# A change to a kernel

A Trainium2 kernel in Tile. Each change is traced through the code before it is run; then its result is given, and at the end why.

## The inputs

From the reference program:

~~~python
D_MODEL = 1024
BATCH = 1
SEQ = 512
DEPTH = 1
MIX_WIDTH = D_MODEL
NSA_WIDTH = MIX_WIDTH // 2
NSA_HEAD_DIM = 64
NSA_HEADS = NSA_WIDTH // NSA_HEAD_DIM
NSA_KV_HEADS = 2
NSA_GROUP = NSA_HEADS // NSA_KV_HEADS
NSA_KV_WIDTH = NSA_KV_HEADS * NSA_HEAD_DIM
CMP_STRIDE = 16
CMP_BLOCK = 2 * CMP_STRIDE
CMP_HIDDEN = 4 * NSA_HEAD_DIM
SEL_BLOCK = 64
N_SELECT = 16
WINDOW = 512
Q_BLOCK = 128
FORCED_SCORE = 1.0e4
MLSTM_WIDTH = MIX_WIDTH - NSA_WIDTH
MLSTM_HEADS = 4
MLSTM_V_DIM = MLSTM_WIDTH // MLSTM_HEADS
MLSTM_QK_DIM = MLSTM_V_DIM // 2
MLSTM_QK_WIDTH = MLSTM_HEADS * MLSTM_QK_DIM
MLSTM_CHUNK = 64
CONV_WIDTH = 4
REL_BUCKETS = 32
REL_MAX_DISTANCE = 128
MEM_TOKENS = 256
XATTN_HEADS = 4
XATTN_HEAD_DIM = D_MODEL // XATTN_HEADS
D_FF = -(-8 * D_MODEL // (3 * 256)) * 256
NORM_EPS = 1e-6
NEG_INF = -1.0e30
IN_WIDTH = sum(IN_SIZES)
IN_OFFSETS = tuple(int(o) for o in np.cumsum(IN_SIZES)[:-1])
kernel_name = 'hymba_nsa_mlstm_hybrid_layer'
~~~

The reference program's inputs, by name, type and shape:

~~~text
x: float32 [1, 512, 1024]
mem: float32 [1, 256, 1024]
rel_bias: float32 [8, 32]
mix_norm_pre: float32 [1, 1024]
w_in: float32 [1, 1024, 2848]
cmp_pos_k: float32 [1, 32, 64]
cmp_pos_v: float32 [1, 32, 64]
cmp_w1_k: float32 [1, 2048, 256]
cmp_w2_k: float32 [1, 256, 64]
cmp_w1_v: float32 [1, 2048, 256]
cmp_w2_v: float32 [1, 256, 64]
conv_w: float32 [1, 4, 512]
conv_b: float32 [1, 512]
mlstm_gate_bias: float32 [1, 2, 4]
mlstm_norm: float32 [1, 512]
w_out: float32 [1, 1024, 1024]
mix_norm_post: float32 [1, 1024]
xattn_norm_pre: float32 [1, 1024]
mem_norm: float32 [1, 1024]
w_xq: float32 [1, 1024, 1024]
w_xkv: float32 [1, 1024, 2048]
w_xo: float32 [1, 1024, 1024]
xattn_norm_post: float32 [1, 1024]
ffn_norm_pre: float32 [1, 1024]
w_gate_up: float32 [1, 1024, 5632]
w_down: float32 [1, 2816, 1024]
ffn_norm_post: float32 [1, 1024]
~~~

## The kernel

This version passes the check below. Parts that the changes do not touch are left out, as marked.

~~~python
import math
from contextlib import ExitStack
import concourse.bass as bass
import concourse.tile as tile
from concourse import mybir
from concourse._compat import with_exitstack
F32 = mybir.dt.float32
F32R = mybir.dt.float32r
AF = mybir.ActivationFunctionType
OP = mybir.AluOpType
AX = mybir.AxisListType
P = 128
S = 512
D = 1024
NT = S // P
KT = D // P
HD = 64
NH = 8
M = 256
FF = 2816
EPS = 1e-6
BIG = 1.0e30
DBG = None
# ... lines 24 to 40 left out
def hybrid_layer(ctx, tc, a, out):
    nc = tc.nc
    ENT = ctx.enter_context
    cst = ENT(tc.tile_pool(name="cst", bufs=1))
    rp = ENT(tc.tile_pool(name="rp", bufs=2))
    wp = ENT(tc.tile_pool(name="wp", bufs=4))
    tp = ENT(tc.tile_pool(name="tp", bufs=4))
    sl = ENT(tc.tile_pool(name="sl", bufs=6))
    yp = ENT(tc.tile_pool(name="yp", bufs=16))
    gp = ENT(tc.tile_pool(name="gp", bufs=24))
    sm = ENT(tc.tile_pool(name="sm", bufs=1))
    dr = ENT(tc.tile_pool(name="dr", bufs=1, space=bass.MemoryType.DRAM))
    psum = tc.tile_pool(name="psA", bufs=1, space=bass.MemoryType.PSUM, reuse_waits="tile")
    ps = psum.__enter__()
    BUFS = {"sc": 3, "tr": 2, "pv": 1, "d": 2}
    POOLPRE = False
    XP = 400
    AP = 400
    MP = 400
    x, mem = a["x"][0], a["mem"][0]
    def dbg(name, ap):
        if DBG is not None:
            DBG(nc, name, ap)
    def bank(tag, name=None):
        return ps.tile([P, 512], F32, tag=tag, name=name or "bk_" + tag, bufs=BUFS[tag])
    def slot(shape, dt=F32, name="slot"):
        return sl.tile(shape, dt, tag="S", name=name)
    def gran(shape=(P, 512), dt=F32, name="gran"):
        return gp.tile(list(shape), dt, tag="G", name=name)
    def ygran(shape=(P, 512), dt=F32, name="y"):
        return yp.tile(list(shape), dt, tag="Y", name=name)
    def sgran(shape=(P, 512), dt=F32, name="s"):
        return gp.tile(list(shape), dt, tag="s", name=name, bufs=7)
    def w4(shape, dt=F32, name="w4"):
        return wp.tile(shape, dt, tag="W", name=name)
    def x4(shape, dt=F32, name="x4"):
        return tp.tile(shape, dt, tag="T", name=name)
    def rawt(shape, name="raw"):
        return rp.tile(shape, F32, tag="raw", name=name)
    def small(shape, name, bufs=2):
        return sm.tile(shape, F32, tag=name, name=name, bufs=bufs)
    def split(hi, lo, src, eng=None, scale=None):
        if scale is None:
            nc.scalar.activation(hi, src, AF.Copy)
            (eng or nc.vector).tensor_tensor(lo, src, hi.bitcast(F32), op=OP.subtract)
        else:
            nc.scalar.activation(hi, src, AF.Copy, scale=scale)
            nc.vector.scalar_tensor_tensor(lo, src, scale, hi.bitcast(F32), op0=OP.mult, op1=OP.subtract)
    def kview(w):
        return w.rearrange("(k p) c -> p k c", p=P)
    w_in = a["w_in"][0]
    wv = kview(w_in)
    cc = cst.tile([P, 257], F32, name="cc")
    nc.scalar.dma_start(cc[:, 0:128], a["consts"][:, 0:128])
    ident, cmask, rowmask = cc[:, 0:128], cc[:, 128:256], cc[:, 256:257]
    mhalf = cst.tile([P, 8], F32, name="mhalf")
    nc.vector.memset(mhalf, -0.5)
    def gain_bc(ap):
        g = [sgran(name="gain") for _ in range(2)]
        for n in range(2):
            nc.scalar.dma_start(g[n], ap[:, 512 * n:512 * n + 512].to_broadcast([P, 512]))
        return g
    class Big:
        def __init__(self, name="hT"):
            self.h = [slot([P, 4, 512], F32R, name=name + "h") for _ in range(2)]
            self.l = [slot([P, 4, 512], F32R, name=name + "l") for _ in range(2)]
        def hi(self, k, c0=0, c1=512):
            return self.h[k // 4][:, k % 4, c0:c1]
        def lo(self, k, c0=0, c1=512):
            return self.l[k // 4][:, k % 4, c0:c1]
        def store(self, g, c0, c1, src):
            split(self.h[g][:, :, c0:c1], self.l[g][:, :, c0:c1], src)
    class Fine:
        def __init__(self, name, n=512, take=None):
            self.name, self.n, self.t, self.take = name, n, {}, take or gran
        def get(self, k):
            if k not in self.t:
                if self.n == 512:
                    self.t[k] = tuple(self.take((P, 512), F32R, name=self.name + q) for q in "hl")
                else:
                    g = gran((P, 2, self.n), F32R, name=self.name)
                    self.t[k] = (g[:, 0, :], g[:, 1, :])
            return self.t[k]
        def hi(self, k, c0=0, c1=None):
            return self.get(k)[0][:, c0:c1 or self.n]
        def lo(self, k, c0=0, c1=None):
            return self.get(k)[1][:, c0:c1 or self.n]
    def rstd_of(ss, n, scale=None):
        e = small([P, n], "rs_e", 4)
        if scale is None:
            nc.vector.tensor_scalar(e, ss, EPS, None, op0=OP.add)
        else:
            nc.vector.tensor_scalar(e, ss, scale, EPS, op0=OP.mult, op1=OP.add)
        r = small([P, n], "rs_r", 4)
        nc.gpsimd.tensor_tensor(r, e, mhalf[:, 0:n], op=OP.pow)
        return r
    def prenorm(xi, i, gain, H, tag="tr"):
        ss = small([P, 1], "ss", 4)
        xn = x4([P, D], name="xn")
        nc.scalar.activation(xn, xi, AF.Square, scale=1.0 / 32.0, accum_out=ss)
        r = rstd_of(ss, 1)
        for g in range(2):
            c = slice(512 * g, 512 * g + 512)
            eng = nc.gpsimd if g == 1 and POOLPRE else nc.vector
            eng.scalar_tensor_tensor(xn[:, c], xi[:, c], r, gain[g], op0=OP.mult, op1=OP.mult)
            b = bank(tag, "bk_pn")
            for k in range(4):
                kk = 4 * g + k
                nc.tensor.transpose(b[:, 128 * k:128 * k + 128], xn[:, 128 * kk:128 * kk + 128], ident)
            b3 = b.rearrange("p (k t) -> p k t", k=4)
            H.store(g, 128 * i, 128 * i + 128, b3)
    def square_sum(ss, src, junk):
        nc.scalar.activation(junk, src, AF.Square, scale=1.0 / 32.0, accum_out=ss)
    def post_first(b, gain):
        t = gran(name="yo")
        ss = small([P, 1], "ss0", 4)
        square_sum(ss, b, t)
        nc.vector.tensor_scalar(ss, ss, EPS, None, op0=OP.add)
        nc.vector.tensor_tensor(t, b, gain[0], op=OP.mult)
        return t, ss
    def post_second(first, b, gain, xi, xo):
        t0, ss0 = first
        t1 = gran(name="yo")
        junk = x4([P, 512], name="pn")
        ss = small([P, 1], "ss1", 4)
        square_sum(ss, b, junk)
        nc.vector.tensor_tensor(t1, b, gain[1], op=OP.mult)
        e = small([P, 1], "rs_e", 4)
        nc.gpsimd.tensor_tensor(e, ss, ss0, op=OP.add)
        r = small([P, 1], "rs_r", 4)
        nc.gpsimd.tensor_tensor(r, e, mhalf[:, 0:1], op=OP.pow)
        for n, t in enumerate((t0, t1)):
            c = slice(512 * n, 512 * n + 512)
            nc.vector.scalar_tensor_tensor(xo[:, c], t, r, xi[:, c], op0=OP.mult, op1=OP.add)
    def mm3(o, wh, wl, xh, xl, start, stop):
        nc.tensor.matmul(o, lhsT=wl, rhs=xh, start=start, stop=False)
        nc.tensor.matmul(o, lhsT=wh, rhs=xl, start=False, stop=False)
        nc.tensor.matmul(o, lhsT=wh, rhs=xh, start=False, stop=stop)
    def dense_T(*args, **kw):
        for _ in dense_tiles(*args, **kw):
            pass
    def dense_tiles(w, c0, nt, X, evac, n=512, tag="d", eng=None):
        raw = rawt([P, KT, 128 * nt])
        if isinstance(c0, int):
            nc.sync.dma_start(raw, kview(w)[:, :, c0:c0 + 128 * nt])
        else:
            for j, c in enumerate(c0):
                nc.sync.dma_start(raw[:, :, 128 * j:128 * j + 128], kview(w)[:, :, c:c + 128])
        for j in range(nt):
            hi, lo = w4([P, KT, P], F32R, name="whi"), w4([P, KT, P], F32R, name="wlo")
            split(hi, lo, raw[:, :, 128 * j:128 * j + 128], eng)
            b = bank(tag, "bk_dT")
            for k in range(KT):
                mm3(b[:, 0:n], hi[:, k], lo[:, k], X.hi(k), X.lo(k), k == 0, k == KT - 1)
            evac(j, b)
            yield
    def dense_N(*args, **kw):
        for _ in dense_steps(*args, **kw):
            pass
    def dense_steps(w, c0, X, nt, evac, tag="d"):
        banks = [bank(tag, "bk_dN") for _ in range(nt)]
        for g in range(2):
            raw = rawt([P, 4, 512])
            nc.sync.dma_start(raw, kview(w)[:, 4 * g:4 * g + 4, c0:c0 + 512])
            for q in range(2):
                hi, lo = w4([P, 2, 512], F32R, name="whi"), w4([P, 2, 512], F32R, name="wlo")
                split(hi, lo, raw[:, 2 * q:2 * q + 2, :])
                if 2 * g + q:
# ... lines 209 to 213 left out
                        mm3(banks[i], X.hi(kk, *t), X.lo(kk, *t), hi[:, k], lo[:, k], kk == 0, kk == KT - 1)
        for i in range(nt):
            evac(i, banks[i])
    def hold(w, c0):
        W = []
        for g in range(2):
            raw = rawt([P, 4, 512])
            nc.sync.dma_start(raw, kview(w)[:, 4 * g:4 * g + 4, c0:c0 + 512])
            for k in range(4):
                W.append((gran((P, 512), F32R, name="whi"), gran((P, 512), F32R, name="wlo")))
                split(*W[-1], raw[:, k, :])
        return W
    def dense_R(W, X, nt, evac, tag="d"):
        for i in range(nt):
            b = bank(tag, "bk_dR")
            t = (128 * i, 128 * i + 128)
            for k in range(KT):
                mm3(b, X.hi(k, *t), X.lo(k, *t), *W[k], k == 0, k == KT - 1)
            evac(i, b)
    H = Big()
    g_row = sgran((1, 2, 256), name="g_row")
    g_row2 = sgran((1, 2, 256), name="g_row")
    ones = cst.tile([1, P], F32, name="ones")
    nc.vector.memset(ones, 1.0)
    g_in = []
    for n, g in enumerate((g_row, g_row2)):
        nc.scalar.dma_start(g.rearrange("o a b -> o (a b)"), a["mix_norm_pre"][:, 512 * n:512 * n + 512])
        b = bank("tr", "bk_g")
        nc.tensor.matmul(b, lhsT=ones, rhs=g.rearrange("o a b -> o (a b)"), start=True, stop=True)
        t = sgran(name="gain")
        nc.vector.tensor_copy(t, b)
        g_in.append(t)
    gb = cst.tile([P, 8], F32, name="gb")
    nc.scalar.dma_start(gb, a["mlstm_gate_bias"][0].rearrange("(o i) h -> o (i h)", o=1).to_broadcast([P, 8]))
    gt_all = cst.tile([P, NT, 24], F32, name="gt_all")
    gl = cst.tile([P, NT, 8], F32, name="gl")
    vst = [gran((P, 4, P), F32R, name="vst") for _ in range(NT)]
    mvx = []
    wa, wm = [], []
    xin = [None] * NT
    def load_x(i):
        if i % 2 == 0:
            xin[i] = slot([P, 2, D], name="xin")
            xin[i + 1] = xin[i][:, 1, :]
            xin[i] = xin[i][:, 0, :]
        nc.sync.dma_start(xin[i], x[128 * i:128 * i + 128, :])
    def load_a(g):
        raw = rawt([P, 4, 288])
        k = slice(4 * g, 4 * g + 4)
        nc.sync.dma_start(raw[:, :, 0:128], wv[:, k, 896:1024])
        nc.sync.dma_start(raw[:, :, 128:280], wv[:, k, 1152:1304])
        nc.sync.dma_start(raw[:, :, 280:288], wv[:, k, 2328:2336])
        for k in range(4):
            hi, lo = gran((P, 288), F32R, name="wah"), gran((P, 288), F32R, name="wal")
            split(hi, lo, raw[:, k, :])
            wa.append((hi, lo))
    def load_m(g):
        raw = rawt([P, 4, 512])
        nc.sync.dma_start(raw, wv[:, 4 * g:4 * g + 4, 1816:2328])
        for k in range(4):
            hi, lo = ygran((P, 512), F32R, name="wmh"), ygran((P, 512), F32R, name="wml")
            split(hi, lo, raw[:, k, :])
            wm.append((hi, lo))
    load_x(0)
    load_a(0)
# ... lines 279 to 286 left out
    rbT = cst.tile([33, NH], F32, name="rbT")
    nc.vector.memset(rbT, 1.0)
    with nc.allow_non_contiguous_dma(reason="256 numbers"):
        nc.scalar.dma_start(rbT[0:32, :], a["rel_bias"].rearrange("h b -> b h"))
    fb = w4([8, 384], name="fb")
# ... lines 292 to 294 left out
    fd = dr.tile([P, NH, 384], F32, name="fd")
# ... lines 296 to 299 left out
    def load_bias(h):
        nB[h] = ygran(name="nB")
        nc.sync.dma_start(nB[h][:, 256:512], bass.AP(tensor=fd.tensor, offset=fd.offset + 127 + 384 * h,
                                                       ap=[[NH * 384 - 1, P], [1, 256]]))
        nc.gpsimd.tensor_copy(nB[h][:, 0:256], nB[h][:, 256:257].to_broadcast([P, 256]))
    for i in range(NT):
        prenorm(xin[i], i, g_in, H)
    nc.scalar.dma_start(cc[:, 128:257], a["consts"][:, 128:257])
    for i in range(NT):
# ... lines 309 to 319 left out
        if i % 2 == 0:
            mvx.append(slot([P, 2, 4, 258], F32R, name="mvx"))
            nc.gpsimd.memset(mvx[-1][:, :, :, 256:258].bitcast(F32), 1.0)
        m = mvx[-1][:, i % 2]
        split(m[:, :, 0:128], m[:, :, 128:256], b.rearrange("p (h d) -> p h d", h=4))
# ... lines 325 to 332 left out
    nc.scalar.activation(e_, e_, AF.Exp, scale=-1.0)
    nc.vector.tensor_scalar(z_, e_, 2.0, None, op0=OP.add)
    nc.vector.reciprocal(z_, z_)
    nc.vector.tensor_tensor(z_, e_, z_, op=OP.mult)
    nc.vector.tensor_tensor(z2, z_, z_, op=OP.mult)
    nc.vector.tensor_scalar(p_, z2, 1.0 / 17.0, None, op0=OP.mult)
    for c in range(7, 0, -1):
        nc.vector.scalar_tensor_tensor(p_, p_, 1.0 / (2 * c + 1), z2, op0=OP.add, op1=OP.mult)
    nc.vector.scalar_tensor_tensor(p_, p_, 1.0, z_, op0=OP.add, op1=OP.mult)
    nc.vector.tensor_scalar(e_, f_, 0.0, None, op0=OP.min)
    nc.vector.scalar_tensor_tensor(f_, p_, -2.0, e_, op0=OP.mult, op1=OP.add)
    ir, lr, mr, br_ = (gran((4, 512), name="rows") for c in range(4))
    for c, dst in ((0, ir), (4, lr)):
        b = bank("tr", "bk_rows")
# ... lines 347 to 359 left out
    rd = dr.tile([4, 512], F32, name="rd")
# ... lines 361 to 364 left out
    ub = cst.tile([P, 14, 4], F32, name="ub")
    bu = bank("tr", "bk_bu")
    gap = small([4, NT, NT], "gap", 1)
    for j in range(NT):
        for i in range(j, NT):
# ... lines 370 to 372 left out
            if i > j:
                if i == j + 1:
                    nc.vector.tensor_copy(gap[:, j, i:i + 1], tot[:, j:j + 1])
                else:
                    nc.vector.tensor_tensor(gap[:, j, i:i + 1], gap[:, j, i - 1:i], tot[:, i - 1:i], op=OP.add)
                t = small([4, P], "ug")
                nc.vector.tensor_scalar(t, src, gap[:, j, i:i + 1], None, op0=OP.add)
                src = t
            nc.tensor.transpose(bu[:, c:c + 4], src, ident[0:4, 0:4])
# ... lines 382 to 384 left out
    pcT = cst.tile([P, NT, P], F32, name="pcT")
    def compressed(kv, i):
# ... lines 387 to 394 left out
        pc = small([P, n, 32], "pc")
        nc.gpsimd.memset(pc, 0.0)
        x0 = 384 - 128 * i + 31
        for h in range(n):
# ... lines 399 to 404 left out
        sc = small([P, n, 1], "sc")
        nc.vector.tensor_reduce(sc, v, axis=AX.X, op=OP.add)
# ... lines 407 to 409 left out
        if i == 0:
            nc.vector.tensor_scalar(cf, cf, rowmask, None, op0=OP.mult)
        nc.vector.tensor_tensor(v, v, cf.to_broadcast([P, n, nv]), op=OP.mult)
        b = bank("tr", "bk_pcT")
        nc.tensor.transpose(b[:, 0:128], pc.rearrange("p h c -> p (h c)"), ident)
        nc.scalar.activation(pcT[:, i], b[:, 0:128], AF.Copy)
    cw = cst.tile([P, 4, 4], F32, name="cw")
    cb = cst.tile([P, 4], F32, name="cb")
    hn = cst.tile([P, 4], F32, name="hn")
    with nc.allow_non_contiguous_dma(reason="a few numbers per channel"):
        for c in range(4):
            nc.scalar.dma_start(cw[:, c, :], a["conv_w"][0][:, 128 * c:128 * c + 128].rearrange("w p -> p w"))
        nc.scalar.dma_start(cb, a["conv_b"][0].rearrange("(c p) -> p c", p=P))
        nc.scalar.dma_start(hn, a["mlstm_norm"][0].rearrange("(c p) -> p c", p=P))
    nc.vector.tensor_scalar(hn, hn, 0.5, None, op0=OP.mult)
    zc, sg = {}, {}
    def ev_conv(base):
        def f(j, b):
            c = base + j
            u = gran(name="u")
            y = zc[c] = gran(name="zc")
            nc.scalar.activation(u, b, AF.Copy)
            nc.vector.tensor_scalar(y, u, cw[:, c, 3:4], cb[:, c:c + 1], op0=OP.mult, op1=OP.add)
            for w in range(3):
                d = 3 - w
                nc.vector.scalar_tensor_tensor(y[:, d:512], u[:, 0:512 - d], cw[:, c, w:w + 1], y[:, d:512],
                                               op0=OP.mult, op1=OP.add)
            nc.scalar.activation(u, y, AF.Tanh, scale=0.5)
            nc.vector.scalar_tensor_tensor(y, u, 1.0, y, op0=OP.add, op1=OP.mult)
        return f
    def ev_mo(base):
        def f(j, b):
            c = base + j
            sg[c] = gran(name="sg")
            nc.scalar.activation(sg[c], b, AF.Tanh, scale=0.5)
            nc.vector.tensor_scalar(sg[c], sg[c], 1.0, hn[:, c:c + 1], op0=OP.add, op1=OP.mult)
        return f
    t0s, wid = [0, 128, 256, 256], [512, 384, 256, 256]
    km, ym = {}, {}
    def mlstm_scores(h):
        o = h % 2
        qm = gran((P, 512), F32R, name="qm")
        r = slice(64 * o, 64 * o + 64)
        kA = gran((P, 512), F32R, name="kmA")
        stack_q(zc[h // 2][r], qm, 64 * o, 0.5)
        dup(kA, zc[2 + h // 2][r], 0.0625)
        if o == 0:
            km["B"] = gran((P, 512), F32R, name="kmB")
        kB = km["B"]
        nc.vector.scalar_tensor_tensor(kB[r], zc[2 + h // 2][r], 0.0625, kA[r].bitcast(F32), op0=OP.mult, op1=OP.subtract)
        rb = gran(name="rb")
        nc.scalar.dma_start(rb, rd[h:h + 1, :].to_broadcast([P, 512]))
        dg = gran((P, NT, P), name="dg")
        nc.gpsimd.tensor_tensor(dg, rb.rearrange("p (i t) -> p i t", i=NT),
                                cmask.rearrange("p (o t) -> p o t", o=1).to_broadcast([P, NT, P]), op=OP.add)
        sT = []
        for j in range(NT):
            b = bank("sc", "bk_ms")
            n = wid[j]
            c = slice(128 * j, 128 * j + 128)
            nc.tensor.matmul(b[:, 0:n], lhsT=kA[:, c], rhs=qm[:, t0s[j]:512], start=True, stop=False)
            nc.tensor.matmul(b[:, 0:n], lhsT=kB[r, c], rhs=qm[r, t0s[j]:512], start=False, stop=True)
            W = sgran(name="W")
            if j == 3:
                nc.gpsimd.memset(W[:, 0:128], 0.0)
            for i in range(j, NT):
                src = dg[:, j, :] if i == j else rb[:, 128 * i:128 * i + 128]
                c = 128 * i - t0s[j]
                nc.scalar.activation(W[:, c:c + 128], src, AF.Exp, bias=ub[:, idx[i, j], h:h + 1])
            nc.vector.tensor_tensor(W[:, 0:n], W[:, 0:n], b[:, 0:n], op=OP.mult)
            if n > 256:
                hl = [ygran((P, 512), F32R, name="s" + q)[:, 0:n] for q in "hl"]
            else:
                hl = ygran((P, 2, 256), F32R, name="sT")
                hl = [hl[:, q, :] for q in range(2)]
            split(*hl, W[:, 0:n], nc.gpsimd)
            sT.append(hl)
        return sT
    def mlstm_out(h, sT):
        hnat = gran((P, NT, P), name="hnat")
        ss = small([P, NT], "mss")
        for i in range(NT):
            b = bank("tr", "bk_mn")
            for j in range(i + 1):
                c = 128 * i - t0s[j]
                for q in range(2):
                    nc.tensor.matmul(b[:, 0:258], lhsT=sT[j][q][:, c:c + 128], rhs=mvx[j // 2][:, j % 2, h, :],
                                     start=j == 0 and q == 0, stop=j == i and q == 1)
            dn = small([P, 1], "dn", 4)
            nc.vector.scalar_tensor_tensor(dn, b[:, 256:257], -1.0, ub[:, 10 + i, h:h + 1], op0=OP.mult, op1=OP.max)
            nc.vector.tensor_tensor(dn, b[:, 256:257], dn, op=OP.max)
            nc.vector.reciprocal(dn, dn)
            t1 = small([P, P], "mt1")
            nc.scalar.activation(t1, b[:, 128:256], AF.Copy, scale=dn)
            nc.vector.scalar_tensor_tensor(hnat[:, i, :], b[:, 0:128], dn, t1, op0=OP.mult, op1=OP.add)
            nc.scalar.activation(t1, hnat[:, i, :], AF.Square, accum_out=ss[:, i:i + 1])
        r = rstd_of(ss, NT, 1.0 / 128.0)
        b = bank("pv", "bk_mt")
        for i in range(NT):
            nc.vector.tensor_scalar(hnat[:, i, :], hnat[:, i, :], r[:, i:i + 1], None, op0=OP.mult)
            nc.tensor.transpose(b[:, 128 * i:128 * i + 128], hnat[:, i, :], ident)
        ym[h] = gran(name="ym")
        nc.vector.tensor_tensor(ym[h], b, sg[h], op=OP.mult)
    posT = {}
    for n in ("k", "v"):
        pt = small([16, P], "pt", 1)
        nc.scalar.dma_start(pt, a["cmp_pos_" + n][0].rearrange("(j r) d -> j (r d)", r=2))
        b = bank("tr", "bk_pos")
        nc.tensor.transpose(b[:, 0:16], pt, ident[0:16, 0:16])
        posT[n] = cst.tile([P, 16], F32, name="posT" + n)
        nc.vector.tensor_copy(posT[n], b[:, 0:16])
    Xb = {}
    def ev_kcvc(j, b):
        n = "kv"[j]
        Xb[n] = [gran((P, 8, 64), name="Xb") for _ in range(2)]
        for X in Xb[n]:
            nc.gpsimd.memset(X, 0.0)
        for kv in range(2):
            for r in range(2):
# ... lines 529 to 535 left out
    def dup(A, src, s=1.0):
        for r in (0, 64):
            nc.scalar.activation(A[r:r + 64], src, AF.Copy, scale=s)
    def stack_q(src, dst, hi, scale):
        lo = 64 - hi
        nc.scalar.activation(dst[hi:hi + 64], src, AF.Copy, scale=scale)
        nc.vector.scalar_tensor_tensor(dst[lo:lo + 64], src, scale, dst[hi:hi + 64].bitcast(F32),
                                       op0=OP.mult, op1=OP.subtract)
    kst = {}
    def ev_k(br):
        def f(j, b):
            A = [ygran((P, 512), F32R, name="kA") for kv in range(2)]
            B = ygran((P, 512), F32R, name="kB")
            for kv in range(2):
                dup(A[kv], b[64 * kv:64 * kv + 64, :])
            for kv in range(2):
                r = slice(64 * kv, 64 * kv + 64)
                nc.vector.tensor_tensor(B[r], b[r, :], A[kv][r].bitcast(F32), op=OP.subtract)
            kst[br] = (A, B)
        return f
    qst = {}
    def ev_q(base):
        def f(j, b):
            for o in range(2):
                t = gran((P, 512), F32R, name="qst")
                h = base + 2 * j + o
                stack_q(b[64 * o:64 * o + 64, :], t, 64 * (h // 4), -0.125)
                qst[h] = t
        return f
    kcmp = cst.tile([P, 64], F32, name="kcmp")
    vz = cst.tile([P, 2, 4, 64], F32, name="vz")
    nc.gpsimd.memset(vz, 0.0)
    hb, w1r = {}, {}
    def comp_load(n, g):
        w1r[n, g] = [ygran((P, 2, 256), name="w1") for _ in range(4)]
        for q in range(4):
            k = 8 * g + 2 * q
            nc.sync.dma_start(w1r[n, g][q], kview(a["cmp_w1_" + n][0])[:, k:k + 2, :])
    def comp_mm(n, g):
        if g == 0:
            hb[n] = [bank("sc", "bk_hb") for _ in range(2)]
        for k in range(8):
            kk = 8 * g + k
            for c in range(2):
                nc.tensor.matmul(hb[n][c][:, 0:64], lhsT=w1r[n, g][k // 2][:, k % 2, 128 * c:128 * c + 128], rhs=Xb[n][g][:, k, :],
                                 start=kk == 0, stop=kk == 15)
    def comp_out(n):
        hid = small([P, 2, 64], "hid", 1)
        th = small([P, 2, 64], "th", 1)
        for c in range(2):
            nc.scalar.activation(th[:, c, :], hb[n][c][:, 0:64], AF.Tanh, scale=0.5)
            nc.vector.scalar_tensor_tensor(hid[:, c, :], th[:, c, :], 1.0, hb[n][c][:, 0:64], op0=OP.add, op1=OP.mult)
        w2 = small([P, 2, 2, 64], "w2")
        for q in range(2 if n == "k" else 1):
            nc.scalar.dma_start(w2[:, :, q, :], a["cmp_w2_" + n][0].rearrange("(c p) d -> p c d", p=P))
        b = bank("pv", "bk_cmp")
        if n == "k":
            for c in range(2):
                nc.tensor.matmul(b[:, 0:64], lhsT=w2[:, c].rearrange("p q d -> p (q d)"), rhs=hid[:, c, :],
                                 start=c == 0, stop=c == 1)
            nc.scalar.activation(kcmp, b[:, 0:64], AF.Copy, scale=0.5)
        else:
            hid4 = gran((P, 4, P), name="hid4")
            nc.vector.tensor_copy(hid4.rearrange("p v (g b) -> p v g b", g=4),
                                  hid.rearrange("p c (v o b) -> p (c v) o b", v=2, o=1).to_broadcast([P, 4, 4, 32]))
            for kv in range(2):
                for c in range(2):
                    nc.tensor.matmul(b[:, 64 * kv:64 * kv + 64], lhsT=hid4[:, 2 * c + kv, :],
                                     rhs=w2[:, c, 0, :], start=c == 0, stop=c == 1)
                for g in range(4):
                    nc.scalar.activation(vz[32 * g:32 * g + 32, kv, g, :], b[32 * g:32 * g + 32, 64 * kv:64 * kv + 64],
                                         AF.Copy, scale=0.5)
    class Mem:
        def __init__(self):
            self.t = [[gran((P, 2, M), F32R, name="mem" + q) for q in "hl"] for _ in range(4)]
        def hi(self, k, c0=0, c1=M):
            return self.t[k // 2][0][:, k % 2, c0:c1]
        def lo(self, k, c0=0, c1=M):
            return self.t[k // 2][1][:, k % 2, c0:c1]
        def store(self, g, c0, c1, src):
            for q in range(2):
                split(*(t[:, :, c0:c1] for t in self.t[2 * g + q]), src[:, 2 * q:2 * q + 2, :])
    w_xkv = a["w_xkv"][0]
    Kx = Fine("Kx", M)
    Vx = {}
    def ev_kx(base):
        def f(j, b):
            split(Kx.hi(base + j), Kx.lo(base + j), b[:, 0:M])
        return f
    def ev_vx(c):
        def f(i, b):
            Vx[i, c] = (gran((P, 512), F32R, name="Vh"), gran((P, 512), F32R, name="Vl"))
            split(*Vx[i, c], b)
        return f
    def mem_norm():
        g_mem = gain_bc(a["mem_norm"])
        G = Mem()
        mi = rawt([P, 2, D])
        nc.sync.dma_start(mi, mem.rearrange("(i p) c -> p i c", p=P))
        for i in range(2):
            prenorm(mi[:, i, :], i, g_mem, G)
        return G
    Y = Fine("yT", take=ygran)
    yr = {}
    def scores(kv, i, pr):
        n = 128 * (i + 1)
        nn = max(n, 256)
        sums = small([P, 2, 2], "sums", 3)
        pt = {}
        for br in range(2):
            for hh in range(2):
# ... lines 647 to 650 left out
                A, B = kst[br]
                nc.tensor.matmul(b[:, 0:nn], lhsT=qst[h][:, t], rhs=A[kv][:, 0:nn], start=True, stop=False)
                nc.tensor.matmul(b[:, 0:nn], lhsT=qst[h][r, t], rhs=B[r, 0:nn], start=False, stop=True)
                s = sgran()
                mx = small([P, 1], "mx", 6)
                nc.vector.tensor_tensor_reduce(out=s[:, 0:n], in0=b[:, 0:n], in1=nB[h][:, 384 - 128 * i:384 - 128 * i + n],
# ... lines 657 to 663 left out
        for br in range(2):
            for hh in range(2):
                s = pt[br, hh]
                c = cf[:, br, hh:hh + 1]
                if (br, hh) == (1, 0):
                    nc.scalar.activation(s[:, 0:n], s[:, 0:n], AF.Copy, scale=c)
                else:
                    eng = nc.gpsimd if (br, hh) == (1, 1) else nc.vector
                    eng.tensor_scalar(s[:, 0:n], s[:, 0:n], c, None, op0=OP.mult)
        return pt
    def values(kv, i, pr, pt):
        m = i + 1
        pTs = []
        rows = [(br, hh) for br in range(2) for hh in range(2)]
        per = {1: 2, 2: 2}.get(m, 1)
        for r0 in range(0, 4, per):
            br, hh = rows[r0]
            if hh == 0:
                pTs.append([x4([P, m, 2, P], F32R, name="pT" + q) for q in "hl"])
            b = bank("tr")
            for z in range(per):
                for j in range(m):
                    nc.tensor.transpose(b[:, 128 * (m * z + j):128 * (m * z + j) + 128],
                                        pt[br, hh + z][:, 128 * j:128 * j + 128], ident)
            b3 = b[:, 0:128 * m * per].rearrange("p (h j t) -> p j h t", h=per, j=m)
            split(*(t[:, :, hh:hh + per, :] for t in pTs[br]), b3)
        b = bank("pv")
        o = b[:, 0:256].rearrange("p (h t) -> p h t", h=2)
        mms = [(br, j, q) for br in range(2) for j in range(m) for q in range(2)]
        for br, j, q in mms:
            nc.tensor.matmul(o, lhsT=vst[j][:, 2 * br + kv, :], rhs=pTs[br][q][:, j],
                             start=(br, j, q) == mms[0], stop=(br, j, q) == mms[-1])
            if (br, j, q) == mms[0]:
                for hh in range(2):
                    nc.tensor.matmul(o[0:64, hh, :], lhsT=vz[:, kv, 2 * pr + hh, :], rhs=pcT[:, i, :],
                                     start=False, stop=False)
        t1 = small([64, 256], "t1")
        nc.scalar.activation(t1, b[64:128, 0:256], AF.Copy)
        kt = 2 * kv + pr
        if i == 0:
            yr[kt] = gran(name="yr")
        for hh in range(2):
            nc.vector.tensor_tensor(yr[kt][64 * hh:64 * hh + 64, 128 * i:128 * i + 128],
                                    b[0:64, 128 * hh:128 * hh + 128], t1[:, 128 * hh:128 * hh + 128], op=OP.add)
        if i == NT - 1:
            split(Y.hi(kt), Y.lo(kt), yr[kt], nc.gpsimd)
    def run(tiles, n=99):
        for _ in range(n):
            if next(tiles, run) is run:
                break
    def prio():
        return tc.high_priority(offset=AP)
    def out_of(h):
        with prio():
            mlstm_out(h, sT[h])
    def scores_of(h):
        with prio():
            sT[h] = mlstm_scores(h)
    def conv_pair(c):
        return dense_tiles(w_in, (1304 + 128 * c, 1560 + 128 * c), 2, H, lambda j, b: ev_conv(2 * j)(c, b))
    sT = {}
    run(conv_pair(0))
    run(dense_tiles(w_in, 2336, 2, H, ev_mo(0)))
    scores_of(0)
    run(conv_pair(1))
    out_of(0)
    scores_of(1)
    run(dense_tiles(w_in, 2336 + 256, 2, H, ev_mo(2)))
    out_of(1)
    scores_of(2)
    run(dense_tiles(w_in, 512, 2, H, ev_kcvc))
    out_of(2)
    scores_of(3)
    for c0, nt, ev, n, g in ((768, 1, ev_k(0), "k", 0), (1024, 1, ev_k(1), "k", 1),
                             (0, 2, ev_q(0), "v", 0), (256, 2, ev_q(4), "v", 1)):
        tiles = dense_tiles(w_in, c0, nt, H, ev)
        run(tiles, 1)
        comp_load(n, g)
        run(tiles)
        comp_mm(n, g)
        if n == "k" and g == 0:
            out_of(3)
        if g:
            comp_out(n)
    for h in range(NH):
        load_bias(h)
    Ym = [slot([P, 4, 512], F32R, name="ym" + q) for q in "hl"]
    for h in range(4):
        Y.t[4 + h] = tuple(t[:, h, :] for t in Ym)
        split(*Y.t[4 + h], ym[h], nc.gpsimd)
    with prio():
        G = mem_norm()
    kx = (t for c in range(4) for t in dense_tiles(w_xkv, 256 * c, 2, G, ev_kx(2 * c), n=M, eng=nc.gpsimd))
    units = [(kv, i, pr) for kv in range(2) for i in range(NT) for pr in range(2)]
    prev = None
    for n, u in enumerate(units):
        with prio():
            if u[2] == 0:
                compressed(u[0], u[1])
            pt = scores(*u)
            if prev:
                values(*prev[0], prev[1])
        prev = (u, pt)
        if n % 2:
            run(kx, 1)
    values(*prev[0], prev[1])
    run(kx)
    psum.__exit__(None, None, None)
    psum = tc.tile_pool(name="psB", bufs=1, space=bass.MemoryType.PSUM, reuse_waits="tile")
    ps = psum.__enter__()
    BUFS.clear()
    BUFS.update({"b": 4, "tr": 2, "d": 2})
    g_post = gain_bc(a["mix_norm_post"])
    g_pre = gain_bc(a["xattn_norm_pre"])
    x1 = [slot([P, 2, D], name="x1") for _ in range(2)]
    for i in range(2):
        nc.scalar.dma_start(x1[i], x[256 * i:256 * i + 256, :].rearrange("(i p) c -> p i c", p=P))
    def res(i):
        return x1[i // 2][:, i % 2, :]
    w_out = a["w_out"][0]
    first = {}
    def ev_first(gain):
        def f(i, b):
            first[i] = post_first(b, gain)
        return f
    H2 = Big()
    def ev_second(i, b):
        post_second(first[i], b, g_post, res(i), res(i))
        prenorm(res(i), i, g_pre, H2)
    dense_N(w_out, 0, Y, NT, ev_first(g_post), "b")
    dense_N(w_out, 512, Y, NT, ev_second, "b")
    for c in range(2):
        dense_N(w_xkv, D + 512 * c, G, 2, ev_vx(c))
    Qx, Ox = Fine("Qx", take=ygran), Fine("Ox", take=ygran)
    def ev_qx(base):
        def f(j, b):
            split(Qx.hi(base + j), Qx.lo(base + j), b, scale=-0.0625)
        return f
    def xhead(h, tag="b"):
        pT = [x4([P, 2, 512], F32R, name="xpT" + q) for q in "hl"]
        for i2 in range(2):
            b = bank(tag, "bk_xs")
            for z in range(2):
                t = (256 * i2 + 128 * z, 256 * i2 + 128 * z + 128)
                o = b[:, 256 * z:256 * z + 256]
                for d in range(2):
                    mm3(o, Qx.hi(2 * h + d, *t), Qx.lo(2 * h + d, *t), Kx.hi(2 * h + d), Kx.lo(2 * h + d), d == 0, d == 1)
            mn = small([P, 2], "xmn", 3)
            nc.vector.tensor_reduce(mn, b.rearrange("p (z m) -> p z m", z=2), axis=AX.X, op=OP.min)
            s = sgran((P, 2, M), name="xs")
            su = small([P, 2], "xsu", 3)
            for z in range(2):
# ... lines 816 to 820 left out
            for z in range(2):
                nc.vector.tensor_scalar(s[:, z, :], s[:, z, :], rc[:, z:z + 1], None, op0=OP.mult)
                for mt in range(2):
                    c = 256 * mt + 128 * z
# ... lines 825 to 836 left out
    for h in range(3):
        dense_T(w_xq, 256 * h + 256, 2, H2, ev_qx(2 * h + 2))
        if h == 2:
            w_second = hold(w_xo, 512)
        with tc.high_priority(offset=XP):
            xhead(h)
    g_post2 = gain_bc(a["xattn_norm_post"])
    g_pre2 = gain_bc(a["ffn_norm_pre"])
    xo_first = dense_steps(w_xo, 0, Ox, NT, ev_first(g_post2), "b")
    for _ in range(3):
        next(xo_first)
    with tc.high_priority(offset=XP):
        xhead(3, "d")
    for _ in xo_first:
        pass
    H3 = Big()
    def ev_second2(i, b):
        post_second(first[i], b, g_post2, res(i), res(i))
        prenorm(res(i), i, g_pre2, H3)
    dense_R(w_second, Ox, NT, ev_second2, "b")
    NF = FF // P
    Gf = Fine("gT")
    for k in range(8):
        Gf.t[k] = tuple(ygran((P, 512), F32R, name="gT" + q) for q in "hl")
    for k in range(2):
        gs = x4([P, 2, 512], F32R, name="gT")
        Gf.t[NF - 2 + k] = (gs[:, 0, :], gs[:, 1, :])
    w_gu = a["w_gate_up"][0]
    def halves():
        W, bs = [], []
        for u in range(2):
            raw = rawt([P, KT, 256])
            nc.sync.dma_start(raw, kview(w_gu)[:, :, FF * u:FF * u + 256])
            for j in range(2):
                c = slice(128 * j, 128 * j + 128)
                if u == 0:
                    hl = [w4([P, KT, P], F32R, name="whi") for _ in range(2)]
                    split(*hl, raw[:, :, c])
                    W.append([[t[:, k] for k in range(KT)] for t in hl])
                else:
                    hl = [[gran((P, 4, P), F32R, name="whi") for _ in range(2)] for _ in range(2)]
                    for g in range(2):
                        split(hl[0][g], hl[1][g], raw[:, 4 * g:4 * g + 4, c])
                    W.append([[t[k // 4][:, k % 4] for k in range(KT)] for t in hl])
                bs.append(bank("b", "bk_dT"))
        for h in range(2):
            t = (256 * h, 256 * h + 256)
# ... lines 884 to 887 left out
    for f in range(NF // 2):
        sil = {}
        def kg(j, b):
            sil[j] = sgran(name="sil")
            nc.scalar.activation(sil[j], b, AF.Silu)
        def ku(j, b):
            t = sil[j]
            nc.vector.tensor_tensor(t, t, b, op=OP.mult)
            k = 2 * f + j
            split(Gf.hi(k), Gf.lo(k), t, nc.gpsimd)
        if f == 0:
            bs = halves()
# ... lines 900 to 905 left out
        dense_T(w_gu, FF + 256 * f, 2, H3, ku, tag="b")
    g_post3 = gain_bc(a["ffn_norm_post"])
    wd = kview(a["w_down"][0])
    psum.__exit__(None, None, None)
    ps = ENT(tc.tile_pool(name="psC", bufs=1, space=bass.MemoryType.PSUM, reuse_waits="tile"))
    BUFS["f"] = 8
    bk = [[bank("f", "bk_ff") for _ in range(2)] for _ in range(NT)]
    LAST = 6
    tail = []
    for g in range(NF // 2):
        raw = rawt([P, 2, D])
        nc.sync.dma_start(raw, wd[:, 2 * g:2 * g + 2, :])
        for q in range(2):
            k = 2 * g + q
            if NF - LAST <= k < NF - 2:
                w2 = slot([P, 2, D], F32R, name="wd")
                hi, lo = w2[:, 0, :], w2[:, 1, :]
            else:
                hi, lo = w4([P, D], F32R, name="whi"), w4([P, D], F32R, name="wlo")
            split(hi, lo, raw[:, q, :])
            if k >= NF - LAST:
                tail.append((k, hi, lo))
                continue
            for i in range(NT):
                t = (128 * i, 128 * i + 128)
                for n in range(2):
                    c = slice(512 * n, 512 * n + 512)
                    mm3(bk[i][n], Gf.hi(k, *t), Gf.lo(k, *t), hi[:, c], lo[:, c], k == 0, False)
    for i in range(NT):
        t = (128 * i, 128 * i + 128)
# ... lines 936 to 944 left out
_INS = ['x', 'mem', 'rel_bias', 'mix_norm_pre', 'w_in', 'cmp_pos_k', 'cmp_pos_v', 'cmp_w1_k', 'cmp_w2_k', 'cmp_w1_v',
        'cmp_w2_v', 'conv_w', 'conv_b', 'mlstm_gate_bias', 'mlstm_norm', 'w_out', 'mix_norm_post', 'xattn_norm_pre',
        'mem_norm', 'w_xq', 'w_xkv', 'w_xo', 'xattn_norm_post', 'ffn_norm_pre', 'w_gate_up', 'w_down', 'ffn_norm_post']
def build(inputs):
    import numpy as np
    import concourse.bacc as bacc
    nc = bacc.Bacc("TRN2", target_bir_lowering=False, num_devices=1)
    arrays, args = {}, {}
    for name in _INS + ["consts"]:
        v = np.ascontiguousarray(inputs[name] if name != "consts" else host_constants())
        arrays[f"in_{name}_dram"] = v
        args[name] = nc.dram_tensor(f"in_{name}_dram", v.shape, mybir.dt.from_np(v.dtype), kind="ExternalInput").ap()
    o = nc.dram_tensor("out_0_dram", (1, S, D), F32, kind="ExternalOutput").ap()
    with tile.TileContext(nc, schedule_with_timeline_sim=True) as tc:
        hybrid_layer(tc, args, o)
    return nc, arrays
def kernel(**inputs):
    from concourse.bass_utils import run_bass_kernel_spmd
    nc, arrays = build(inputs)
    r = run_bass_kernel_spmd(nc, [arrays], core_ids=[0])
    return r.results[0]["out_0_dram"]
~~~

## The check

Each version is built for the chip and then run in the instruction-level simulator with its race detector on. The run must end, and the outputs must be finite and agree with the reference within bounds. A version can fail by a data race, a semaphore race, a deadlock, NaN or inf, wrong values, a read of memory that it has not written, or a refusal by the build. The simulator fills memory that was never written with NaN and refuses most reads of bytes that still belong to an earlier tile. Tile gives a tile its slot at its first write; tiles of one tag take their slots in the order in which the code first writes them, while other ready work may be reordered; a deadlock over slots is found when the kernel is built.

## Change 1, to the kernel above

~~~diff
--- before.py
+++ after.py
@@ -47,7 +47,7 @@
     tp = ENT(tc.tile_pool(name="tp", bufs=4))
     sl = ENT(tc.tile_pool(name="sl", bufs=6))
     yp = ENT(tc.tile_pool(name="yp", bufs=16))
-    gp = ENT(tc.tile_pool(name="gp", bufs=24))
+    gp = ENT(tc.tile_pool(name="gp", bufs=17))
     sm = ENT(tc.tile_pool(name="sm", bufs=1))
     dr = ENT(tc.tile_pool(name="dr", bufs=1, space=bass.MemoryType.DRAM))
     psum = tc.tile_pool(name="psA", bufs=1, space=bass.MemoryType.PSUM, reuse_waits="tile")
@@ -67,6 +67,8 @@
         return sl.tile(shape, dt, tag="S", name=name)
     def gran(shape=(P, 512), dt=F32, name="gran"):
         return gp.tile(list(shape), dt, tag="G", name=name)
+    def mgran(shape=(P, 512), dt=F32, name="m"):
+        return gp.tile(list(shape), dt, tag="m", name=name, bufs=8)
     def ygran(shape=(P, 512), dt=F32, name="y"):
         return yp.tile(list(shape), dt, tag="Y", name=name)
     def sgran(shape=(P, 512), dt=F32, name="s"):
@@ -95,8 +97,8 @@
     ident, cmask, rowmask = cc[:, 0:128], cc[:, 128:256], cc[:, 256:257]
     mhalf = cst.tile([P, 8], F32, name="mhalf")
     nc.vector.memset(mhalf, -0.5)
-    def gain_bc(ap):
-        g = [sgran(name="gain") for _ in range(2)]
+    def gain_bc(ap, take=None):
+        g = [(take or sgran)(name="gain") for _ in range(2)]
         for n in range(2):
             nc.scalar.dma_start(g[n], ap[:, 512 * n:512 * n + 512].to_broadcast([P, 512]))
         return g
@@ -118,7 +120,7 @@
                 if self.n == 512:
                     self.t[k] = tuple(self.take((P, 512), F32R, name=self.name + q) for q in "hl")
                 else:
-                    g = gran((P, 2, self.n), F32R, name=self.name)
+                    g = self.take((P, 2, self.n), F32R, name=self.name)
                     self.t[k] = (g[:, 0, :], g[:, 1, :])
             return self.t[k]
         def hi(self, k, c0=0, c1=None):
@@ -220,7 +222,8 @@
             raw = rawt([P, 4, 512])
             nc.sync.dma_start(raw, kview(w)[:, 4 * g:4 * g + 4, c0:c0 + 512])
             for k in range(4):
-                W.append((gran((P, 512), F32R, name="whi"), gran((P, 512), F32R, name="wlo")))
+                take = mgran if g else gran
+                W.append((take((P, 512), F32R, name="whi"), take((P, 512), F32R, name="wlo")))
                 split(*W[-1], raw[:, k, :])
         return W
     def dense_R(W, X, nt, evac, tag="d"):
@@ -264,7 +267,7 @@
         nc.sync.dma_start(raw[:, :, 128:280], wv[:, k, 1152:1304])
         nc.sync.dma_start(raw[:, :, 280:288], wv[:, k, 2328:2336])
         for k in range(4):
-            hi, lo = gran((P, 288), F32R, name="wah"), gran((P, 288), F32R, name="wal")
+            hi, lo = gran((P, 288), F32R, name="wah"), mgran((P, 288), F32R, name="wal")
             split(hi, lo, raw[:, k, :])
             wa.append((hi, lo))
     def load_m(g):
@@ -448,18 +451,18 @@
     km, ym = {}, {}
     def mlstm_scores(h):
         o = h % 2
-        qm = gran((P, 512), F32R, name="qm")
+        qm = mgran((P, 512), F32R, name="qm")
         r = slice(64 * o, 64 * o + 64)
-        kA = gran((P, 512), F32R, name="kmA")
+        kA = mgran((P, 512), F32R, name="kmA")
         stack_q(zc[h // 2][r], qm, 64 * o, 0.5)
         dup(kA, zc[2 + h // 2][r], 0.0625)
         if o == 0:
-            km["B"] = gran((P, 512), F32R, name="kmB")
+            km["B"] = mgran((P, 512), F32R, name="kmB")
         kB = km["B"]
         nc.vector.scalar_tensor_tensor(kB[r], zc[2 + h // 2][r], 0.0625, kA[r].bitcast(F32), op0=OP.mult, op1=OP.subtract)
-        rb = gran(name="rb")
+        rb = mgran(name="rb")
         nc.scalar.dma_start(rb, rd[h:h + 1, :].to_broadcast([P, 512]))
-        dg = gran((P, NT, P), name="dg")
+        dg = mgran((P, NT, P), name="dg")
         nc.gpsimd.tensor_tensor(dg, rb.rearrange("p (i t) -> p i t", i=NT),
                                 cmask.rearrange("p (o t) -> p o t", o=1).to_broadcast([P, NT, P]), op=OP.add)
         sT = []
@@ -486,7 +489,7 @@
             sT.append(hl)
         return sT
     def mlstm_out(h, sT):
-        hnat = gran((P, NT, P), name="hnat")
+        hnat = mgran((P, NT, P), name="hnat")
         ss = small([P, NT], "mss")
         for i in range(NT):
             b = bank("tr", "bk_mn")
@@ -508,7 +511,9 @@
         for i in range(NT):
             nc.vector.tensor_scalar(hnat[:, i, :], hnat[:, i, :], r[:, i:i + 1], None, op0=OP.mult)
             nc.tensor.transpose(b[:, 128 * i:128 * i + 128], hnat[:, i, :], ident)
-        ym[h] = gran(name="ym")
+        if h % 2 == 0:
+            ym[h] = x4([P, 2, 512], name="ym")
+            ym[h], ym[h + 1] = (ym[h][:, q, :] for q in range(2))
         nc.vector.tensor_tensor(ym[h], b, sg[h], op=OP.mult)
     posT = {}
     for n in ("k", "v"):
@@ -580,12 +585,12 @@
                 nc.tensor.matmul(hb[n][c][:, 0:64], lhsT=w1r[n, g][k // 2][:, k % 2, 128 * c:128 * c + 128], rhs=Xb[n][g][:, k, :],
                                  start=kk == 0, stop=kk == 15)
     def comp_out(n):
-        hid = small([P, 2, 64], "hid", 1)
-        th = small([P, 2, 64], "th", 1)
+        ht = sgran((P, 2, 2, 64), name="hid")
+        hid, th = ht[:, 0], ht[:, 1]
         for c in range(2):
             nc.scalar.activation(th[:, c, :], hb[n][c][:, 0:64], AF.Tanh, scale=0.5)
             nc.vector.scalar_tensor_tensor(hid[:, c, :], th[:, c, :], 1.0, hb[n][c][:, 0:64], op0=OP.add, op1=OP.mult)
-        w2 = small([P, 2, 2, 64], "w2")
+        w2 = small([P, 2, 2, 64], "w2", 1)
         for q in range(2 if n == "k" else 1):
             nc.scalar.dma_start(w2[:, :, q, :], a["cmp_w2_" + n][0].rearrange("(c p) d -> p c d", p=P))
         b = bank("pv", "bk_cmp")
@@ -616,7 +621,7 @@
             for q in range(2):
                 split(*(t[:, :, c0:c1] for t in self.t[2 * g + q]), src[:, 2 * q:2 * q + 2, :])
     w_xkv = a["w_xkv"][0]
-    Kx = Fine("Kx", M)
+    Kx = Fine("Kx", M, mgran)
     Vx = {}
     def ev_kx(base):
         def f(j, b):
@@ -628,12 +633,12 @@
             split(*Vx[i, c], b)
         return f
     def mem_norm():
-        g_mem = gain_bc(a["mem_norm"])
+        g_mem = gain_bc(a["mem_norm"], mgran)
         G = Mem()
         mi = rawt([P, 2, D])
         nc.sync.dma_start(mi, mem.rearrange("(i p) c -> p i c", p=P))
         for i in range(2):
-            prenorm(mi[:, i, :], i, g_mem, G)
+            prenorm(mi[:, i, :], i, g_mem, G, "d")
         return G
     Y = Fine("yT", take=ygran)
     yr = {}
@@ -701,7 +706,7 @@
         nc.scalar.activation(t1, b[64:128, 0:256], AF.Copy)
         kt = 2 * kv + pr
         if i == 0:
-            yr[kt] = gran(name="yr")
+            yr[kt] = mgran(name="yr")
         for hh in range(2):
             nc.vector.tensor_tensor(yr[kt][64 * hh:64 * hh + 64, 128 * i:128 * i + 128],
                                     b[0:64, 128 * hh:128 * hh + 128], t1[:, 128 * hh:128 * hh + 128], op=OP.add)
@@ -726,18 +731,17 @@
     run(dense_tiles(w_in, 2336, 2, H, ev_mo(0)))
     scores_of(0)
     run(conv_pair(1))
+    scores_of(1)
     out_of(0)
-    scores_of(1)
     run(dense_tiles(w_in, 2336 + 256, 2, H, ev_mo(2)))
+    scores_of(2)
     out_of(1)
-    scores_of(2)
     run(dense_tiles(w_in, 512, 2, H, ev_kcvc))
+    scores_of(3)
     out_of(2)
-    scores_of(3)
     for c0, nt, ev, n, g in ((768, 1, ev_k(0), "k", 0), (1024, 1, ev_k(1), "k", 1),
-                             (0, 2, ev_q(0), "v", 0), (256, 2, ev_q(4), "v", 1)):
+                             (0, 1, ev_q(0), "v", 0), (128, 1, ev_q(2), "v", 1)):
         tiles = dense_tiles(w_in, c0, nt, H, ev)
-        run(tiles, 1)
         comp_load(n, g)
         run(tiles)
         comp_mm(n, g)
@@ -751,9 +755,7 @@
     for h in range(4):
         Y.t[4 + h] = tuple(t[:, h, :] for t in Ym)
         split(*Y.t[4 + h], ym[h], nc.gpsimd)
-    with prio():
-        G = mem_norm()
-    kx = (t for c in range(4) for t in dense_tiles(w_xkv, 256 * c, 2, G, ev_kx(2 * c), n=M, eng=nc.gpsimd))
+    fill = dense_tiles(w_in, 256, 2, H, ev_q(4), eng=nc.gpsimd)
     units = [(kv, i, pr) for kv in range(2) for i in range(NT) for pr in range(2)]
     prev = None
     for n, u in enumerate(units):
@@ -764,10 +766,15 @@
             if prev:
                 values(*prev[0], prev[1])
         prev = (u, pt)
-        if n % 2:
-            run(kx, 1)
+        if n in (1, 3) or n > 6:
+            run(fill, 1)
+        if n == 5:
+            run(fill)
+            with prio():
+                G = mem_norm()
+            fill = (t for c in range(4) for t in dense_tiles(w_xkv, 256 * c, 2, G, ev_kx(2 * c), n=M, eng=nc.gpsimd))
     values(*prev[0], prev[1])
-    run(kx)
+    run(fill)
     psum.__exit__(None, None, None)
     psum = tc.tile_pool(name="psB", bufs=1, space=bass.MemoryType.PSUM, reuse_waits="tile")
     ps = psum.__enter__()
@@ -856,6 +863,8 @@
     dense_R(w_second, Ox, NT, ev_second2, "b")
     NF = FF // P
     Gf = Fine("gT")
+    for k in range(16, 20):
+        Gf.t[k] = tuple(mgran((P, 512), F32R, name="gT" + q) for q in "hl")
     for k in range(8):
         Gf.t[k] = tuple(ygran((P, 512), F32R, name="gT" + q) for q in "hl")
     for k in range(2):
~~~

### Trace

1. Hunks in order.
 - Pool gp: tag G 24→17; new tag m, 8 slots of 2 KiB.
 - `gain_bc` and `Fine` take an allocator.
 - `hold`: the g=1 half (8 tiles) moves to m.
 - `load_a`: `wal` (8) moves to m.
 - mLSTM: qm, kmA, kmB, rb, dg and hnat move to m; ym becomes two T tiles of `[P, 2, 512]`.
 - `comp_out`: hid and th become one s tile; w2 drops to one buffer.
 - Kx (8 tiles), g_mem (2) and yr (4) move to m; the memory prenorm uses bank tag d.
 - Order: `scores_of(h+1)` precedes `out_of(h)`; q columns 256..511 move into the unit loop as `fill`, and `mem_norm` moves into it too.
 - Gf 16..19 move to m.

2. Space per partition. G falls by 7·2048 = 14336 and m adds 16384, so +2048. hid and th were 2·64·4 = 512 each with one buffer, −1024; w2 is 1024 bytes and loses one buffer, −1024. The sum is zero. T tiles stay at 4096 bytes, since ym is 2·512·4. Space is unchanged.

3. Rule for slots. First writes of one tag's tiles keep code order, and other ready work may pass. If the tiles still needed later in code order fit at each first write, progress is assured. Where they do not fit, the release needed must not depend on the blocked write. The base version already relies on the second case: `scores` takes s tiles for four (br, hh) pairs while `values` of the previous unit still has its four to read, eight against seven. So an over-count alone is not a deadlock; each needs its chain followed.

4. New names. `ym[h], ym[h + 1] = (ym[h][:, q, :] for q in range(2))`: does the generator index a replaced entry? Unpacking exhausts the generator before either store, so both halves come from the tile. Heads 1 and 3 use the half stored by heads 0 and 2. Each half is written by `tensor_tensor(ym[h], b, sg[h])` before the split to Ym. `ht[:, 0]` is `[P,2,64]` with the old strides, so `p c (v o b) -> p (c v) o b` still groups evenly. For n = "v" only `w2[:, :, 0, :]` is loaded, and `w2[:, c, 0, :]` is all that is read.

5. The q heads. Before, columns 0 and 256 with two tiles each gave heads 0..3 and 4..7. Now `(0, 1, ev_q(0))` gives heads 0,1, `(128, 1, ev_q(2))` gives 2,3, and fill at 256 with two tiles and `ev_q(4)` gives 4..7. Fill runs at n = 1 and n = 3. The line setting h in `scores` is left out; `64 * (h // 4)` in `ev_q` pairs heads 4..7 with kv=1, which starts at n = 8. They are written first. H is still read at n = 3: S holds H 4 plus Ym 2 = 6 of 6, because mvx is last read by `out_of(3)`, before Ym; x1 comes after the loop.

6. The kx trips. After n = 5, fill is eight tiles; `n > 6` runs it at n = 7..15, nine calls, so all eight are done. `G` is bound before the generator is advanced. Raw: the q raw spans n = 1..3, then mi, then the kx raws, at most two live.

7. Tag G in the early part: vst 4 + wah 8 = 12, then vst plus rows after wa is dead; later vst 4, zc 4, sg 4, Xb 4 and a transient u, at most 17, with zc[0], zc[2] and sg[0] dead by Xb. Some gate lines are left out.

8. G at n = 5: vst 4, qst 8 (heads 0..3 are needed by units 6 and 7), Mem 8: 20 against 17. Does it lock? Mem's first five tiles fit; the `l` of t[2] and both of t[3] wait. `scores` of unit 6 releases two qst and of unit 7 two more, giving the three wanted. Those scores must not need Mem. They need sc and s, hence `values` of units 5 and 6, hence T. xn of i=0 is done once its transposes are in bank d; one d bank then stays held by the blocked store. i=1 g=0 uses the other bank, writes tiles that already exist, frees it, and g=1 reuses it. So both xn release T. Tag tr is untouched, because the call passes "d". No cycle.

9. Tag m. `wal` is 8 of 8, its readers before the mLSTM part (partly left out). Scores need qm, kA, kB, rb, dg = 5, and hnat one more with kB. At n = 5: yr0, yr1 and g_mem 2 = 4.

10. m with Kx. yr0 ends in `values` at n = 7, yr1 at n = 8. Kx0..Kx5 are written at n = 7..12, yr2 at n = 9, yr3 at n = 10: eight live. Kx6 at n = 13 is the ninth. It waits for yr2, whose split is in `values` of unit 14 at n = 15; Kx7 waits for yr3, split after the loop. The blocked tiles hold two d banks. The printed unit code takes tr, pv, T, s and Y, and the later units write no new m tile. Also yr2 follows Kx0 and Kx1 in m order; those need Mem, which needs `scores` of units 6 and 7. No circle closes.

11. `hold` at h == 2. m has Kx4..7 live (`Kx.hi(2 * h + d)`), so four of eight tiles fit, two wait for `xhead(2)`, two for `xhead(3)`. Does `xhead(3)` wait for `hold`? Qx 6 and 7 come from `dense_T` placed before `hold`. The raw of g=1 stays held; `xo_first` cycles its raws through the other slot, and `xhead(3)` itself uses bank d, T and s in its printed lines. In G, Vx 8 + hold 8 = 16 of 17; yo comes after `xhead(3)`, when Vx is dead. This closes as well.

12. FFN. Gf 8..15 are 16 of 17 G; `halves` takes eight, dead before f = 4. Gf 16..19 fill m after `dense_R` has read the held weights. The tail takes k ≥ 16 only, so G is free for the end.

13. Tag Y. Two heads of sT are 6 + 6 = 12 of 16. `comp_load` first gives sT[3] 6 + w1 4 + ev_k 3 = 13. T: ym 2, free before the four pT of `values`. The s tile for ht adds one where W is transient. hb holds two of three sc banks while no printed scores run. Engines: fill's gpsimd split reads raw and hi in SBUF, legal since GpSimd, as the Trainium skill says under PSUM, cannot touch PSUM; `ev_q` keeps PSUM on ScalarE and VectorE.

14. Weighing. No certain fault appears. The riskiest access is the first write of Kx6 with m full, closed by `split(Y.hi(kt), Y.lo(kt), yr[kt], nc.gpsimd)` at `i == NT - 1`, which releases yr without needing Kx. The remaining risk is a slot deadlock through left-out lines. The forecast is that the version passes.

Verdict before the run: it passes the check (chance of passing: 80 in 100).

### Result

The version passed the check.

## Why change 1 passed

A near version deadlocked:

~~~text
DeadlockException: Deadlock detected!
Tile yr_3018 (needed by I-3019, InstTensorTensor from kernel.py::711) is waiting for a slot of tag 'G' of pool 'gp' (bufs=17); all of that tag's slots are held by memh_2387, memh_2389, memh_2391, memh_2393, meml_2388, meml_2390, meml_2392, meml_2394, qst_2011, qst_2014, qst_2201, qst_2204, vst_110, vst_111, vst_112, vst_113, yr_2898.
Tile bk_pv_3107 (needed by I-3108, InstMatmult from kernel.py::699) is waiting for a slot of tag 'pv' of pool 'psA' (bufs=1); all of that tag's slots are held by bk_pv_3009.
[cut]
~~~

From that version to this one:

~~~diff
--- before.py
+++ after.py
@@ -707,5 +707,5 @@
         kt = 2 * kv + pr
         if i == 0:
-            yr[kt] = gran(name="yr")
+            yr[kt] = mgran(name="yr")
         for hh in range(2):
             nc.vector.tensor_tensor(yr[kt][64 * hh:64 * hh + 64, 128 * i:128 * i + 128],
~~~

The change cuts G from 24 to 17 slots, and the likeliest break is late in the unit loop. After heads 0 to 3 are done, G holds `vst` 4, the four remaining `qst` and `Mem` 8: 16 of 17. The line that keeps this right is `yr[kt] = mgran(name="yr")`: `values` of units 8 and 9 then need no G slot at all.

The near version differs only there, with `yr[kt] = gran(name="yr")`. Its message lists exactly those 16 tiles plus `yr_2898`, and `yr_3018` waits. Likely these are `yr[2]` and `yr[3]`, first written in `values` of units 8 and 9. `bk_pv_3009`, likely unit 9's only `pv` bank, cannot be released, so the next `values` waits for `bk_pv_3107`. Then unit 14's `values`, whose split would free `yr[2]`, cannot be reached. The `Mem` tiles cannot free a slot either, even once the Kx tiles are done: `dense_N(w_xkv, D + 512 * c, G, 2, ev_vx(c))`, after the loop, still reads them.

In m the eight slots are also oversubscribed: at n = 13 `Kx6` is the ninth behind Kx0 to Kx5, `yr[2]` and `yr[3]`. It waits only for `split(Y.hi(kt), Y.lo(kt), yr[kt], nc.gpsimd)`, which needs no `Kx`.

The deciding rule comes from the statement of the check and the message: a tile takes its slot at its first write, in code order within its tag, and the builder refuses a cycle.

On a chip. No chip run of this version is shown, and a pass in the simulator leaves that open.

The trace in hindsight. The forecast was right. Steps 8 and 10 decided it: 20 G tiles against 17 at n = 5, with `scores` of units 6 and 7 needed to free the rest, and nine m tiles against eight at n = 13. Recounted, both hold. Step 8 stopped at n = 7 and never stated that G is left with one slot when `yr[2]` and `yr[3]` arrive, the place where the near version locked; step 10 placed them in m and closed that queue. Steps 5 and 8 rested on the left-out lines of `scores` that choose `h`, step 9 partly on left-out early lines, and step 7 on left-out gate lines. The pass settles the doubts of steps 7 to 11 for the build only.

To carry over. When a pool tag is shrunk and tiles move to a new tag, recount both tags at every later first write of a long-lived tile inside a pipelined loop. For each tile over the count, check that the release it waits for does not depend on that same blocked write.
